# A change to a kernel

A Trainium2 kernel in raw Bass. Each change is traced through the code before it is run; then its result is given, and at the end why.

## The inputs

From the reference program:

~~~python
D_MODEL = 1024
BATCH = 1
SEQ = 512
DEPTH = 2
GRID_W = 64
CTX_LEN = 256
N_AB = (DEPTH + 1) // 2
N_C = DEPTH // 2
A_HEADS = 8
A_KV_HEADS = 2
A_HEAD_DIM = 64
A_WIDTH = A_HEADS * A_HEAD_DIM
A_KV_WIDTH = A_KV_HEADS * A_HEAD_DIM
WINDOW = 128
Q_BLOCK = WINDOW
ROPE_BASE = 10000.0
B_WIDTH = D_MODEL // 2
CONV_W = 3
AB_IN_WIDTH = 2 * A_WIDTH + 2 * A_KV_WIDTH + 4 * B_WIDTH
AB_OUT_WIDTH = A_WIDTH + B_WIDTH
C_HEADS = 8
C_KEY_DIM = 128
C_VAL_DIM = D_MODEL // C_HEADS
C_F_WIDTH = C_HEADS * C_KEY_DIM
C_I_WIDTH = C_HEADS * C_VAL_DIM
C_IN_WIDTH = 3 * C_F_WIDTH + 2 * C_I_WIDTH
CHUNK = 32
DEEPNORM_ALPHA = (2 * DEPTH) ** 0.25
DEEPNORM_BETA = (8 * DEPTH) ** -0.25
LN_EPS = 1e-5
RMS_EPS = 1e-6
N_EVEN = (DEPTH + 1) // 2
N_ODD = DEPTH // 2
HEAD_DIM = 64
ATT_HEADS = D_MODEL // (2 * HEAD_DIM)
ATT_WIDTH = ATT_HEADS * HEAD_DIM
ROPE_DIM = HEAD_DIM // 4
ROPE_THETA = 500000.0
DILATED_BRANCHES = ((128, 1), (512, 4), (2048, 16))
ATT_BLOCK = 128
NEG_INF = -1e30
def setup_inputs(seed=0):
    out = dict(first_inputs(seed))
    for name, value in second_inputs(seed + 1).items():
        if name != "x":
            out[name + "_2"] = value
    return out
def setup_inputs(seed=0):
    import zlib
    import numpy as np
    out = dict(_drawn_inputs(seed))
    spreads = {}
    factors = {'ctx': 3.771,
     'sink_ab': 64.0,
     'gnorm_c': 6.724,
     's5_a_re_2': 200.0,
     'rg_conv_b_2': 3.287,
     'rg_b_r_2': 62.602,
     'rg_b_i_2': 26.327,
     's5_a_im_2': 30.32,
     's5_log_dt_2': 36.08,
     's5_b_re_2': 42.248,
     's5_b_im_2': 40.176,
     's5_c_re_2': 41.632,
     's5_c_im_2': 40.872}
    for name, (base, spread) in spreads.items():
        noise = np.random.default_rng([zlib.crc32(name.encode()), seed]).standard_normal(out[name].shape)
        drawn = base * np.exp(spread * noise) if base else spread * noise
        out[name] = __import__('jax').numpy.asarray(drawn.astype(out[name].dtype))
    for name, factor in factors.items():
        out[name] = (out[name] * factor).astype(out[name].dtype)
    return out
~~~

## The kernel

This version passes the check below. Parts that the changes do not touch are left out, as marked.

~~~python
from contextlib import ExitStack
import numpy as np
import concourse.bass as bass
from concourse import mybir
F32 = mybir.dt.float32
U32 = mybir.dt.uint32
I32 = mybir.dt.int32
ALU = mybir.AluOpType
ACT = mybir.ActivationFunctionType
AX = mybir.AxisListType
P = 128
D = 1024
KD = D // P
L = 512
LC = 256
TL = L // P
TC = LC // P
LT = L + LC
HEADS = 8
# ... lines 20 to 27 left out
WC = 256
WSLOTS = 3
HH = 2
LEVELS = (64, 32, 16, 8, 4, 2, 1)
TWO_PI = 2.0 * np.pi
# ... lines 33 to 39 stand in the diff
        out[name] = (at, at + n)
        at += n
    return out, at
def make_tables():
    lay, width = table_layout()
    t = np.zeros((P, width), np.float32)
    def put(name, a):
        t[:, lay[name][0]:lay[name][1]] = a
# ... lines 48 to 52 left out
    put("win_hi", np.where(i[None, :] <= i[:, None], 0.0, NEG))
    off = 0
    for qt in range(TL):
        q = qt * P + i[:, None]
        k = np.arange((qt + 1) * P)[None, :]
        d = q - k
        n = ((d >= 0) & (d <= 128)).astype(int) + ((d >= 0) & (d % 4 == 0)) + ((d >= 0) & (d % 16 == 0))
        b = np.where(n > 0, 8.0 * np.log(np.maximum(n, 1)), NEG)
# ... lines 61 to 72 stand in the diff
            o = m % period
            if o < used:
# ... lines 75 to 79 left out
    put("rot_ax", rotation(32, 16, 32))
# ... lines 81 to 83 left out
    for p in range(P):
        o = p % DH
        pos = (tok // 64 if o < 32 else tok % 64).astype(np.float32)
# ... lines 87 to 100 left out
def program(nc, a, out, stop=99):
    lay, tw = table_layout()
    ctx = ExitStack()
    with ctx:
        sems = {}
        def sem(name):
            if name not in sems:
                sems[name] = ctx.enter_context(nc.semaphore(name))
            return sems[name]
# ... lines 110 to 116 left out
        def view(at, *dims, name="part"):
            made_views[0] += 1
            t = nc.alloc_sbuf_tensor_at(f"{name}{made_views[0]}", [P, *dims], F32, offset=base + 4 * at)
            return t[(slice(None),) * (1 + len(dims))]
        TAB = view(take_words(tw), tw, name="tables")
        def tab(name, lo=0, hi=None):
            s, e = lay[name]
            return TAB[:, s + lo:(e if hi is None else s + hi)]
        IDENT, ONES = tab("ident"), tab("ones")
        VEC = view(take_words(256), 256, name="vectors")
        MOD = view(take_words(96), 2, 24, 2, name="mods")
        SM = view(take_words(512), 512, name="small")
        bc_at = take_words(2 * D)
# ... lines 130 to 133 left out
        X = view(x_at, 6, D, name="resid")
# ... lines 135 to 143 left out
        filled = sem("psum_filled")
        emptied = {"v": sem("dve_emptied"), "a": sem("act_emptied")}
        units, order, by_engine = {}, [], {"v": 0, "a": 0}
# ... lines 147 to 160 left out
        ACV = view(w + 18192, 2, LT, name="a_conv")
        ROT = view(w + 14608, 2, L, name="rot")
        TAB_FIRST = lay["pick"][1]
# ... lines 164 to 166 left out
        ATMP = view(w + 20240, 2, WC, name="a_tmp")
        SC = view(w + 20752, KD, 32, name="silu_cond")
        PICK = tab("pick")
        assert w + 21008 <= 53100
        hg = [[view(w + 6144 * b + 1536 * k, HH, LT, name=("h_z", "h_t", "h_k", "h_p")[k]) for b in range(2)] for k in range(4)]
        HZ, HT_, HK, HP = hg
# ... lines 173 to 198 stand in the diff
            else:
                share = (2, 2, 2, 1, 0, 2, 1, 0) if len(units) == 5 else (2, 2, 2, 1, 1, 2, 2, 0)
            at = [sum(share[:i]) for i in range(9)]
            return [halves[at[i]:at[i + 1]] for i in range(8)]
# ... lines 203 to 222 left out
        SCOS, SSIN = view(xc, PAIRS, P, name="s_cos"), view(hi_at, PAIRS, P, name="s_sin")
# ... lines 224 to 229 left out
        SCP = [view(w + 11264 + 2560 * i, CH + 1, PAIRS, SC_, name="s_cp") for i in range(2)]
# ... lines 231 to 237 stand in the diff
        SD = view(w + 20992, 16, name="s_d")
        SROW = TAB[:, lv_at:lv_at + P]
        SQ = [TAB[:, lv_at + P + 256 * i:lv_at + P + 256 * (i + 1)].rearrange("p (j c) -> p j c", j=16) for i in range(3)]
        assert w + 21024 <= 53100
        EG = view(ht_at, TL, D, name="e_weighted")
        C_DIAG, N_DIAG = view(w + 19456, TL, P, name="c_diag"), view(w + 20512, TL, P, name="n_diag")
        INV_SQRT_D = 2.0 ** -5
        assert INV_SQRT_D ** 2 * D == 1.0
# ... lines 246 to 300 left out
            def link(self, ins):
                ins.then_inc(self.sem, 1)
                self.n += 1
                self.eng.wait_ge(self.sem, self.n)
        def read_of(label):
            _, e, k = units[label]
            return emptied[e], k
        def product_filled(unit):
            return sem("products_filled"), products[unit] + 1
        def product_emptied(unit):
            return sem("products_emptied"), products[unit] + 1
        def product_bank(unit):
            return obank[products[unit] % 2]
        def fill_of(label):
            return own_fill.get(label, (filled, units[label][0] + 1))
        def bank(label):
            return ring[units[label][0] % 3]
# ... lines 318 to 328 left out
        block = ctx.enter_context(nc.Block())
        V_C, V_CC, V_BADA, V_CONV, V_NPRE, V_NFFN = 0, 8, 16, 64, 76, 92
# ... lines 331 to 343 left out
        def cols(wap, c0, n=WC, k0=0, kt=KD):
            return [(0, n, wap[k0 * P:(k0 + kt) * P, c0:c0 + n].rearrange("(k p) n -> p k n", p=P))]
# ... lines 346 to 411 left out
        HEAD = {"A": (0, 4, 1, 5, 2, 6, 3, 7), "E": tuple(range(HEADS))}
# ... lines 413 to 424 left out
        FILLS = {"A": AB_FILL, "E": E_FILL}
# ... lines 426 to 433 stand in the diff
                n = len(order)
                if n >= 3:
                    e, k = units[order[n - 3]][1:]
                    pe.wait_ge(emptied[e], k)
                by_engine[engine] += 1
                units[label] = (n, engine, by_engine[engine])
                order.append(label)
                return ring[n % 3]
            def chunk(pieces, kt=KD):
                n = len(chunks)
                s = n % WSLOTS
                chunks.append((pieces, kt))
                wcount[s] += 16 * len(pieces)
                pe.wait_ge(wload[s], wcount[s])
                return WR[:, s]
# ... lines 449 to 694 left out
            def head_rows(c):
                wt = a["w_out_ab"][0][:, c * WC:(c + 1) * WC]
# ... lines 697 to 784 left out
            for t in range(TL):
                pe.wait_ge(sem("x1_ready"), t + 1)
                turn_tiles("h1.", X, (t,), "va"[t % 2])
# ... lines 788 to 791 left out
                return
# ... lines 793 to 800 stand in the diff
                product_half(unit, 0)
                product_half(unit, 1)
            def product_half(unit, half):
# ... lines 804 to 810 stand in the diff
                    if n >= 2:
                        pe.wait_ge(sem("products_emptied"), n - 1)
                n = products[unit]
                wv = c_weights[kind, key]
                ps = obank[n % 2]
                if kind in "zq" and part < 2:
# ... lines 817 to 823 left out
                else:
                    t = 2 * part + half
# ... lines 826 to 830 left out
                last.then_inc(sem("products_filled"), 1)
# ... lines 832 to 855 stand in the diff
                pe.wait_ge(sem("s5_dt_rows"), 1)
                ps = take("s5rows", "v")
                pe.transpose(ps[:, 0:64], SROW[0:64, :], IDENT[0:64, 0:64]).then_inc(filled, 1)
# ... lines 859 to 877 left out
            mod_next(15)
# ... lines 879 to 938 stand in the diff
                    if st == LAST and i == 5:
                        s5_rows()
                        turn_heads(0, take("cy0", "v"))
                    elif st == LAST and i == 6:
# ... lines 943 to 949 stand in the diff
            if stop <= 2:
# ... lines 951 to 955 left out
            def s5_turns(label, src, ps0, eng):
# ... lines 957 to 1189 left out
        def _(act):
# ... lines 1191 to 1281 left out
            def attention(kind, PB, PT, scale, sink, between, fill=None):
                n = NT_ATT[kind] * HEADS
                for what, i in att_events(n, FILLS[kind]):
# ... lines 1285 to 1289 left out
                    elif what == "scores":
                        nb = len(att_blocks(kind, qt))
# ... lines 1292 to 1298 left out
                        ins = act.activation(PB[:, i % 2, 0:nb * P], ps[:, 0:nb * P], ACT.Exp,
                                             bias=SM[:, col:col + 1], scale=scale,
# ... lines 1301 to 1306 left out
                    elif what == "turn" and i % 2 == 0:
                        nb = len(att_blocks(kind, qt))
# ... lines 1309 to 1320 left out
            def woven(unit):
# ... lines 1322 to 1327 left out
                elif unit[0] == "x_again":
                    act.wait_ge(*fill_of("bg1.11"))
                    for c in range(4):
                        cs = slice(c * WC, (c + 1) * WC)
                        act.dma_start(X[:, 0:TL, cs], a["x"][0][:, cs].rearrange("(t p) n -> p t n", p=P)).then_inc(sem(f"x_again{c}"), 16)
                elif unit[0] == "ctx_again":
                    act.dma_start(X[:, TL:6, :], a["ctx"][0].rearrange("(t p) n -> p t n", p=P)).then_inc(sem("ctx_again"), 16)
# ... lines 1335 to 1352 left out
            def h1_tile(t):
                act.wait_ge(*fill_of(f"h1.{t}"))
                j = 0 if t < TL else 1
                for k in range(KD):
                    ins = act.activation(HT[:, k, t * P:(t + 1) * P], bank(f"h1.{t}")[:, k * P:(k + 1) * P], ACT.Identity,
                                         bias=MOD[:, 1, k, j:j + 1], scale=MOD[:, 1, 8 + k, j:j + 1])
# ... lines 1359 to 1370 left out
            def take_product(unit):
                kind, k, part = unit
# ... lines 1373 to 1383 left out
                else:
                    if unit == G_UNITS[0]:
                        act.wait_ge(sem("hg_w"), 7 * (LAST - 1))
                    ins = act.activation(CG[k][:, 2 * part:2 * part + 2, :], two, ACT.Silu)
                ins.then_inc(sem("products_emptied"), 1)
            DEC = [SM[:, 128 + 12 * b:140 + 12 * b] for b in range(2)]
            def small_exp(st):
                t = HT_[st % 2]
                act.wait_ge(sem("hg_abs"), st + 1)
                act.activation(t[:, :, :], t[:, :, :], ACT.Exp, scale=-1.0).then_inc(sem("hg_small"), 1)
            def log1p(st):
                t = HT_[st % 2]
                act.wait_ge(sem("hg_small"), st + 1)
                act.activation(t[:, :, :], t[:, :, :], ACT.Ln, bias=ONES[:, 0:1]).then_inc(sem("hg_ln"), 1)
            PL = [SM[:, 352 + 12 * b:364 + 12 * b].rearrange("p (h c) -> p h c", h=HH) for b in range(2)]
# ... lines 1399 to 1422 stand in the diff
            def root(hbs, n):
                ms = SM[:, 160:192].rearrange("p (t h) -> p t h", t=TL)[:, :, HH * hbs.start:HH * hbs.stop]
# ... lines 1425 to 1431 stand in the diff
                for s in range(CH):
                    act.dma_start(SROW[48:64, 32 * s:32 * s + 32], a["s5_d_2"][0].rearrange("(j g) c -> j (g c)", g=2)).then_inc(sem("s5_rows_in"), 16)
            def heads_hi(hb):
                act.wait_ge(*fill_of(f"cy{hb}"))
                act.activation(C_HI[:, HH * hb:HH * hb + HH, :], bank(f"cy{hb}")[:, :].rearrange("p (j t) -> p j t", j=HH),
                               ACT.Copy, scale=GN).then_inc(sem("cy_hi"), 1)
# ... lines 1438 to 1455 left out
            for st, (hb, d) in enumerate(STEPS):
# ... lines 1457 to 1464 left out
                for part, n in enumerate((4 * HH, HH)):
                    act.wait_ge(*fill_of(f"kt{st}.{part}"))
# ... lines 1467 to 1497 left out
            act.wait_ge(*fill_of(f"oi{LAST}"))
# ... lines 1499 to 1708 left out
        def _(dve):
# ... lines 1710 to 1851 left out
            def add_window(qt, scores):
# ... lines 1853 to 1855 left out
                if 0 < qt < TL - 1:
                    both = TAB[:, lay["win_lo"][0]:lay["win_hi"][1]].rearrange("p (b c) -> p b c", c=P)
# ... lines 1858 to 1862 left out
            def attention(kind, PB, PT, scale, sink, finish, fill=None):
                n = NT_ATT[kind] * HEADS
                for what, i in att_events(n, FILLS[kind]):
# ... lines 1866 to 1870 left out
                    elif what == "scores":
                        nb = len(att_blocks(kind, qt))
# ... lines 1873 to 1889 left out
                    elif what == "scale":
                        nb, d0 = len(att_blocks(kind, qt)), 40 + 16 * (qt % 2) + place
# ... lines 1892 to 1902 left out
                    elif what == "turn" and i % 2:
                        nb = len(att_blocks(kind, qt))
# ... lines 1905 to 1908 left out
                        dve.tensor_copy(PT[:, i % 2, 0:nb * P], ps[:, 0:nb * P]).then_inc(emptied["v"], 1)
                    elif what == "finish":
                        qt = i
                        dve.wait_ge(sem(f"{kind}_values"), (qt + 1) * HEADS)
# ... lines 1913 to 1927 left out
            QS = 128.0 ** -0.5
            DEC = [SM[:, 128 + 12 * b:140 + 12 * b].rearrange("p (h c) -> p h c", h=HH) for b in range(2)]
            PL = [SM[:, 352 + 12 * b:364 + 12 * b].rearrange("p (h c) -> p h c", h=HH) for b in range(2)]
            def abs_z(st):
                z = HZ[st % 2]
                dve.wait_ge(*product_emptied(("z", st, 2)))
                dve.scalar_tensor_tensor(out=HT_[st % 2][:, :, :], in0=z[:, :, :], scalar=-1.0, in1=z[:, :, :],
                                         op0=ALU.mult, op1=ALU.max).then_inc(sem("hg_abs"), 1)
            def log_f_and_sums(st):
                b = st % 2
                dve.wait_ge(sem("hg_ln"), st + 1)
# ... lines 1939 to 1960 stand in the diff
                dve.wait_ge(sem("hg_k"), st + 1)
# ... lines 1962 to 2042 stand in the diff
                dve.tensor_copy(SD, bank("s5rows")[:, 48:64]).then_inc(emptied["v"], 1)
                dve.wait_ge(*read_of("s5rows"))
            def normed_heads(hb):
                if hb == 0 or hb == 3:
                    dve.wait_ge(sem("c_root"), 2 if hb else 1)
                    ms = MS[:, :, HH * hb:HH * (hb + 1 if hb else 3)]
                    link(dve.reciprocal(ms, ms))
                dve.wait_ge(*product_emptied(("g", hb, 1)))
# ... lines 2051 to 2057 left out
            def heads_lo(hb):
                dve.wait_ge(sem("cy_hi"), hb + 1)
                dve.scalar_tensor_tensor(out=C_LO[hb][:, :, :], in0=bank(f"cy{hb}")[:, :].rearrange("p (j t) -> p j t", j=HH), scalar=GN,
                                         in1=C_HI[:, HH * hb:HH * hb + HH, :], op0=ALU.mult, op1=ALU.subtract).then_inc(emptied["v"], 1)
                dve.wait_ge(*read_of(f"cy{hb}"))
            MS = SM[:, 160:192].rearrange("p (t h) -> p t h", t=TL)
            abs_z(0)
            log_f_and_sums(0)
# ... lines 2066 to 2090 stand in the diff
                level_scores(st, 3)
                if more:
                    level_operand(7 * st + 5)
                    log_f_and_sums(st + 1)
                else:
                    dve.wait_ge(sem("s5_dt_in"), 16)
                    dve.tensor_copy(SROW[32:48, :].rearrange("j (g p) -> j g p", g=2),
                                    SM[32:48, 240:242].unsqueeze(2).to_broadcast([16, 2, DH])).then_inc(sem("s5_dt_rows"), 1)
# ... lines 2099 to 2111 left out
                    normed_heads(2)
                level_scores(st, 6)
# ... lines 2114 to 2120 stand in the diff
            C3 = TWO_PI - C1 - C2
            PI_ = 3.1415925
# ... lines 2123 to 2439 left out
            def ffn(l, i, count):
# ... lines 2441 to 2446 left out
                for what, half, c in ffn_steps():
# ... lines 2448 to 2466 left out
                    cs = slice(c * 512, (c + 1) * 512)
# ... lines 2468 to 2543 left out
            def out_lo(t):
                dve.wait_ge(sem("rg_out_hi"), t + 1)
                dve.tensor_tensor(R_LO[:, t, :], RM[:, t, :], R_HI[:, t, :], ALU.subtract).then_inc(sem("rg_out_lo"), 1)
            for t in range(8):
                if t == 2:
                    slot, kt, w_hi, _, _, _, done, count_ = splits[split_no["om0.0"]]
                    dve.wait_ge(done, count_)
                    dve.tensor_tensor(W_LO[slot][:, 0:kt, :], WR[:, slot, 0:kt, :], w_hi[:, 0:kt, :], ALU.subtract).then_inc(sem("w_lo_v"), 1)
# ... lines 2552 to 2564 left out
        @block.gpsimd
# ... lines 2566 to 2581 stand in the diff
                    made["lo"] += 1
# ... lines 2583 to 2586 left out
                    pool.tensor_tensor(W_LO[slot][:, 0:kt, :], WR[:, slot, 0:kt, :], w_hi[:, 0:kt, :], ALU.subtract).then_inc(sem("w_lo"), 1)
            lo_upto("q0")
            for i in range(2 * KD):
                t0, t1 = ((0, L), (L, LT))[i // KD]
                pool.wait_ge(sem("h_hi"), i + 1)
                pool.tensor_tensor(H_LO[:, i % KD, t0:t1], HT[:, i % KD, t0:t1], H_HI[:, i % KD, t0:t1], ALU.subtract).then_inc(sem("h_lo"), 1)
            lo_upto("bg1")
            for qt in range(6):
# ... lines 2595 to 2600 left out
                pool.tensor_tensor(Y_LO[:, :, ts], AY[:, :, ts], Y_HI[:, :, ts], ALU.subtract).then_inc(sem("y_lo"), 1)
# ... lines 2602 to 2632 left out
            def s5_tables():
# ... lines 2634 to 2653 left out
                doubled(slice(8, PAIRS), 6).then_inc(sem("s5_tables"), 1)
                pool.wait_ge(sem("s5_tables"), 1)
            def x_lo_parts(index):
                for t in range(TL):
                    ts = slice(t * P, (t + 1) * P)
                    pool.wait_ge(sem("x_hi"), TL * index + t + 1)
                    pool.tensor_tensor(X_LO[:, :, ts], NT[:, :, ts], X_HI[:, :, ts], ALU.subtract).then_inc(sem("x_lo"), 1)
            def ffn(l):
# ... lines 2662 to 2668 left out
                at = 0
# ... lines 2670 to 2715 left out
~~~

## The check

Each version is built for the chip and then run in the instruction-level simulator with its race detector on. The run must end, and the outputs must be finite and agree with the reference within bounds. A version can fail by a data race, a semaphore race, a deadlock, NaN or inf, wrong values, a read of memory that it has not written, or a refusal by the build. The simulator fills memory that was never written with NaN and refuses most reads of bytes that still belong to an earlier tile.

## Change 1, to the kernel above

~~~diff
--- before.py
+++ after.py
@@ -33,7 +33,7 @@
 MAGIC = 12582912.0
 def table_layout():
     sizes = [("ident", P), ("ones", P), ("pick", 2), ("win_lo", P), ("win_hi", P), ("dil", 1280),
-             ("lv_f", 64 * len(LEVELS)), ("lv_b", 64 * len(LEVELS)), ("rot_ax", P), ("rot_pt", P),
+             ("lv", P * len(LEVELS)), ("rot_ax", P), ("rot_pt", P),
              ("cos_ax", L), ("sin_ax", L), ("chunk", L), ("cols", 6)]
     at, out = 0, {}
     for name, n in sizes:
@@ -61,12 +61,9 @@
         t[:, lay["dil"][0] + off:lay["dil"][0] + off + (qt + 1) * P] = b
         off += (qt + 1) * P
     for li, h in enumerate(LEVELS):
-        right = np.array([c for c in range(P) if (c // h) % 2 == 1])
-        left = np.array([c for c in range(P) if (c // h) % 2 == 0])
-        f = (i[:, None] // (2 * h) == right[None, :] // (2 * h)) & ((i[:, None] // h) % 2 == 0)
-        b = (i[:, None] // (2 * h) == left[None, :] // (2 * h)) & ((i[:, None] // h) % 2 == 1)
-        t[:, lay["lv_f"][0] + 64 * li:lay["lv_f"][0] + 64 * li + 64] = f
-        t[:, lay["lv_b"][0] + 64 * li:lay["lv_b"][0] + 64 * li + 64] = b
+        block, side = i // (2 * h), i // h
+        met = (block[:, None] == block[None, :]) & (side[:, None] != side[None, :])
+        t[:, lay["lv"][0] + P * li:lay["lv"][0] + P * li + P] = met
     def rotation(period, half, used):
         r = np.zeros((P, P), np.float32)
         for m in range(P):
@@ -173,26 +170,29 @@
         HW = [view(w + 12288 + 1024 * b, HH, L, name="h_w") for b in range(2)]
         HQ = [view(w + 14336 + 1024 * b, HH, L, name="h_q") for b in range(2)]
         HI = [view(w + 16384 + 1536 * b, 6, HH * P, name="h_i") for b in range(2)]
-        HSC = [view(at, TL * HH, P, name="h_scores") for at in (bc_at, w + 19456)]
+        HSC = [view(bc_at + L * b, TL, P, name="h_scores") for b in range(2)]
+        HKS = view(w + 19456, L, name="h_keys")
+        HK_SIDES = [[view(w + 6144 * b + 3072, HH, LT + h, name="h_k") for h in LEVELS] for b in range(2)]
+        HP_REFS = [view(w + 6144 * b + 4608, HH, LT + 1, name="h_p") for b in range(2)]
         xc = x_at + 4 * D
-        HS = view(xc, 5, HH, P, name="h_states")
+        HS = view(xc, 5, 2, P, name="h_states")
         HKT = [view(gt_at + D, 4 * HH, P, name="h_kt"), view(xc + 1280, HH, P, name="h_kt")]
         HO = view(hi_at, TL, D, name="h_out")
         CG = [view(at, TL, WC, name="c_gate") for at in (w + 14336, w + 16384, w, w + 1024)]
-        HSQ = view(bc_at + D, TL, WC, name="h_sq")
+        HSQ = view(bc_at + D, TL, P, name="h_sq")
         GN = SM[:, 376:377]
         assert w + 20480 <= 53100, free
-        STEPS = [(hb, d) for hb in range(HEADS // HH) for d in range(2)]
+        STEPS = [(hb, j) for hb in range(HEADS // HH) for j in range(HH)]
         LAST = len(STEPS) - 1
         G_UNITS = [("g", c, part) for c in range(4) for part in range(2)]
         products = {}
         def c_slots(st):
-            hb, d = STEPS[st]
+            hb, j = STEPS[st]
             units = [("z", st + 1, part) for part in range(3)] if st + 1 < len(STEPS) else []
             if hb + 1 < HEADS // HH:
-                units += [("iq"[d == 0], hb + 1, part) for part in range(2 if d == 0 else 3)]
+                units += [("iq"[j == 0], hb + 1, part) for part in range(2 if j == 0 else 3)]
             else:
-                units += G_UNITS[3:] if d else G_UNITS[:3]
+                units += G_UNITS[3:] if j else G_UNITS[:3]
             halves = [unit + (half,) for unit in units for half in range(2)]
             if st == LAST:
                 share = (2, 2, 2, 2, 2, 0, 0, 0)
@@ -231,7 +231,7 @@
         SDG = view(w + 10240, PAIRS, SC_, name="s_dg")
         SBRAW = [view(w + 17408 + 256 * i, 16, 16, name="s_br") for i in range(2)]
         SCRAW = [view(w + 17920 + 256 * i, 4, DH, name="s_cr") for i in range(2)]
-        lv_at = lay["lv_f"][0]
+        lv_at = lay["lv"][0]
         ST3 = view(w + 9728, PAIRS, SC_, name="s_t")
         ST4 = TAB[:, lv_at + P:lv_at + P + 512].rearrange("p (j c) -> p j c", j=16)
         SPR = view(w + 20480, 32, 16, name="s_par")
@@ -426,8 +426,7 @@
         def hg_seq(d):
             c, l = [TL, TL + 1], list(range(TL))
             return c + l if d == 0 else c[::-1] + l[::-1]
-        def pos(ap, n, h, side):
-            return ap.rearrange("p g (b s h) -> p g b s h", s=2, h=h)[:, :, :, side, :]
+        SEQ = [hg_seq(d) for d in range(2)]
         @block.tensor
         def _(pe):
             def take(label, engine):
@@ -793,8 +792,12 @@
             pe.wait_ge(*read_of("h1.2"))
             pe.wait_ge(*read_of("h1.3"))
             wc = a["w_in_c"][0]
-            C_COLS = {"z": lambda key: 1024 * (1 + key % 2) + (key // 2) * WC, "q": lambda key: key * WC,
-                      "i": lambda key: 3072 + key * WC, "g": lambda key: 4096 + key * WC}
+            C_COLS = {"q": 0, "i": 3072, "g": 4096}
+            def c_pieces(kind, key):
+                if kind == "z":
+                    return [(d * P, P, wc[:, 1024 * (1 + d) + key * P:1024 * (1 + d) + (key + 1) * P]
+                             .rearrange("(k p) n -> p k n", p=P)) for d in range(2)]
+                return cols(wc, C_COLS[kind] + key * WC)
             C_PARTS = {"z": 3, "q": 2, "i": 3, "g": 2}
             c_weights, c_release = {}, {}
             def product(unit):
@@ -804,7 +807,7 @@
                 kind, key, part = unit
                 if half == 0:
                     if part == 0:
-                        c_weights[kind, key] = chunk(cols(wc, C_COLS[kind](key)))
+                        c_weights[kind, key] = chunk(c_pieces(kind, key))
                         c_release[kind, key] = len(released)
                         released.append((None, 0))
                     n = products[unit] = len(products)
@@ -832,24 +835,28 @@
                 if part == C_PARTS[kind] - 1:
                     released[c_release[kind, key]] = (sem("products_filled"), n + 1)
             def levels(st, i):
-                d = STEPS[st][1]
                 pe.wait_ge(sem("hg_w"), 7 * st + i + 1)
                 ps = take(f"lv{st}.{i}", "v")
                 W = HW[(7 * st + i) % 2]
-                for j in range(TL * HH):
-                    c4, h = divmod(j, HH)
-                    wt = W[:, h, c4 * P:(c4 + 1) * P]
-                    rv = wt.rearrange("p (b s h) -> p b s h", s=2, h=LEVELS[i])
-                    last = pe.matmul(ps[:, j * 64:(j + 1) * 64], wt, rv[:, :, 1 - d, :], start=True, stop=True)
+                for c in range(TL):
+                    cs = slice(c * P, (c + 1) * P)
+                    last = pe.matmul(ps[:, cs], W[:, 0, cs], W[:, 1, cs], start=True, stop=True)
                 last.then_inc(filled, 1)
-            def inside(hb):
+            def across(st, c, o, stop):
+                b, cs = st % 2, slice(c * P, (c + 1) * P)
+                for d in range(2):
+                    last = pe.matmul(o, HT_[b][:, d, cs], HS[:, SEQ[d].index(c) - 1, d, :], start=d == 0, stop=stop and d == 1)
+                return last
+            def inside(st, whole):
+                hb, j = STEPS[st]
                 I_ = HI[hb % 2]
-                pe.wait_ge(*read_of(f"lv{2 * hb + 1}.6"))
-                ps = take(f"oo{hb}", "v")
-                for j in range(TL * HH):
-                    ch, h = divmod(j, HH)
-                    last = pe.matmul(ps[:, j * P:(j + 1) * P], HSC[hb % 2][:, j, :], I_[:, ch, h * P:(h + 1) * P],
-                                     start=True, stop=True)
+                pe.wait_ge(*read_of(f"lv{st}.6"))
+                ps = take(f"oo{st}", "v")
+                for c in range(TL):
+                    o = ps[:, c * P:(c + 1) * P]
+                    if whole:
+                        across(st, c, o, False)
+                    last = pe.matmul(o, HSC[st % 2][:, c, :], I_[:, c, j * P:(j + 1) * P], start=not whole, stop=True)
                 last.then_inc(filled, 1)
             def s5_rows():
                 pe.wait_ge(sem("s5_rows_in"), 16 * (2 + CH))
@@ -879,60 +886,55 @@
             product(("i", 0, 1))
             product(("i", 0, 2))
             mod_turn(1, 11)
-            for st, (hb, d) in enumerate(STEPS):
+            for st, (hb, hj) in enumerate(STEPS):
                 b, q = st % 2, hb % 2
                 Q_, I_ = HQ[q], HI[q]
-                seq = hg_seq(d)
                 slots = c_slots(st)
                 def between(i):
                     for kind, key, part, half in slots[i]:
                         product_half((kind, key, part), half)
                 pe.wait_ge(sem("hg_ks"), st + 1)
-                for part, chs in enumerate((seq[0:4], seq[4:5])):
+                for part, js in enumerate((range(0, 4), range(4, 5))):
                     ps = take(f"kt{st}.{part}", "a")
-                    for j, ch in enumerate(chs):
-                        for h in range(HH):
-                            o = (HH * j + h) * P
-                            last = pe.transpose(ps[:, o:o + P], HZ[b][:, h, ch * P:(ch + 1) * P], IDENT)
+                    for j in js:
+                        for d in range(2):
+                            o, ch = (2 * (j - js[0]) + d) * P, SEQ[d][j]
+                            last = pe.transpose(ps[:, o:o + P], HZ[b][:, d, ch * P:(ch + 1) * P], IDENT)
                     last.then_inc(filled, 1)
                 levels(st, 0)
                 if st == 0:
                     gate_row(1, 0)
                 between(0)
-                if d == 0 and hb:
-                    inside(hb - 1)
+                if st:
+                    inside(st - 1, True)
                 pe.wait_ge(*product_emptied(("i", hb, 2)))
-                for part, chs in enumerate((seq[0:4], seq[4:5])):
+                for part, js in enumerate((range(0, 4), range(4, 5))):
                     pe.wait_ge(*read_of(f"kt{st}.{part}"))
                     ps = take(f"su{st}.{part}", "v")
-                    for j, ch in enumerate(chs):
-                        for h in range(HH):
-                            o = (HH * j + h) * P
-                            last = pe.matmul(ps[:, o:o + P], HKT[part][:, HH * j + h, :], I_[:, ch, h * P:(h + 1) * P],
+                    for j in js:
+                        for d in range(2):
+                            o, ch = (2 * (j - js[0]) + d) * P, SEQ[d][j]
+                            last = pe.matmul(ps[:, o:o + P], HKT[part][:, 2 * (j - js[0]) + d, :], I_[:, ch, hj * P:(hj + 1) * P],
                                              start=True, stop=True)
                     last.then_inc(filled, 1)
-                if d:
-                    pe.wait_ge(*product_emptied(("q", hb, 1)))
-                    pe.wait_ge(sem("hg_k_both"), hb + 1)
-                    ps = take(f"dg{st}", "v")
-                    for j in range(TL * HH):
-                        ch, h = divmod(j, HH)
-                        last = pe.matmul(ps[:, j * P:(j + 1) * P], HK[0][:, h, ch * P:(ch + 1) * P],
-                                         Q_[:, h, ch * P:(ch + 1) * P], start=True, stop=True)
-                    last.then_inc(filled, 1)
+                pe.wait_ge(*product_emptied(("q", hb, 1)))
+                pe.wait_ge(sem("hg_k_both"), st + 1)
+                ps = take(f"dg{st}", "v")
+                for c in range(TL):
+                    cs = slice(c * P, (c + 1) * P)
+                    last = pe.matmul(ps[:, cs], HKS[:, cs], Q_[:, hj, cs], start=True, stop=True)
+                last.then_inc(filled, 1)
                 levels(st, 1)
                 between(1)
                 levels(st, 2)
                 between(2)
                 pe.wait_ge(sem("hg_qi"), st + 1)
                 pe.wait_ge(*read_of(f"su{st}.1"))
-                ps = take(f"oi{st}", "v")
-                for j in range(2, 6):
-                    for h in range(HH):
-                        o = seq[j] * WC + h * P
-                        last = pe.matmul(ps[:, o:o + P], HT_[b][:, h, seq[j] * P:(seq[j] + 1) * P], HS[:, j - 1, h, :],
-                                         start=True, stop=True)
-                last.then_inc(filled, 1)
+                if st == LAST:
+                    ps = take(f"oi{st}", "v")
+                    for c in range(TL):
+                        last = across(st, c, ps[:, c * P:(c + 1) * P], True)
+                    last.then_inc(filled, 1)
                 for i in range(3, 7):
                     levels(st, i)
                     between(i)
@@ -943,7 +945,7 @@
                         turn_heads(1, take("cy1", "v"))
                         turn_heads(2, take("cy2", "v"))
                 between(7)
-            inside(HEADS // HH - 1)
+            inside(LAST, False)
             last_heads = take("cy3", "v")
             out_wide("y1", a["w_out_c"][0], C_HI, lambda y, ts: C_LO[y // HH][:, y % HH, ts], rows_ready=lambda y: read_of(f"cy{y // HH}"),
                      before=(6, lambda: turn_heads(3, last_heads)))
@@ -1399,24 +1401,21 @@
             def keys(st):
                 if st >= 2:
                     act.wait_ge(sem("hg_w"), 7 * (st - 1))
-                if st >= 2 and st % 2 == 0:
-                    act.wait_ge(*fill_of(f"dg{st - 1}"))
                 act.wait_ge(*product_emptied(("z", st, 2)))
                 act.activation(HK[st % 2][:, :, :], HZ[st % 2][:, :, :], ACT.Sigmoid, scale=-1.0).then_inc(sem("hg_k"), 1)
             def state_factors(st):
-                b, d = st % 2, STEPS[st][1]
+                b = st % 2
                 act.wait_ge(sem("hg_sums"), st + 1)
                 act.activation(DEC[b], DEC[b], ACT.Exp)
-                if d:
-                    act.activation(HZ[b][:, :, :], HP[b][:, :, :], ACT.Exp)
+                act.activation(HZ[b][:, 1, :], HP[b][:, 1, :], ACT.Exp)
                 act.wait_ge(sem("hg_k"), st + 1)
-                for h in range(HH):
-                    for c in range(TL if d else TL + TC):
-                        cs = slice(c * P, (c + 1) * P)
-                        last = act.activation((HT_ if d else HZ)[b][:, h, cs], HP[b][:, h, cs], ACT.Exp, scale=-1.0, bias=PL[b][:, h, c:c + 1])
-                if d == 0:
-                    last = act.activation(HT_[b][:, :, 0:L], HP[b][:, :, 0:L], ACT.Exp)
-                last.then_inc(sem("hg_exps"), 1)
+                for c in range(TL + TC):
+                    cs = slice(c * P, (c + 1) * P)
+                    act.activation(HZ[b][:, 0, cs], HP[b][:, 0, cs], ACT.Exp, scale=-1.0, bias=PL[b][:, 0, c:c + 1])
+                for c in range(TL):
+                    cs = slice(c * P, (c + 1) * P)
+                    act.activation(HT_[b][:, 1, cs], HP[b][:, 1, cs], ACT.Exp, scale=-1.0, bias=PL[b][:, 1, c:c + 1])
+                act.activation(HT_[b][:, 0, 0:L], HP[b][:, 0, 0:L], ACT.Exp).then_inc(sem("hg_exps"), 1)
             def level_exp(g):
                 act.wait_ge(sem("hg_warg"), g + 1)
                 act.activation(HW[g % 2][:, :, :], HW[g % 2][:, :, :], ACT.Exp).then_inc(sem("hg_wexp"), 1)
@@ -1425,7 +1424,7 @@
                 act.wait_ge(sem("c_ms"), n)
                 act.activation(ms, ms, ACT.Sqrt, scale=1.0 / P, bias=EPS_RMS).then_inc(sem("c_root"), 1)
             def s5_row_loads():
-                act.wait_ge(*read_of(f"lv{LAST - 1}.6"))
+                act.wait_ge(*read_of(f"lv{LAST}.0"))
                 act.dma_start(SM[32:48, 240:242], a["s5_log_dt_2"][0].rearrange("(j g) -> j g", g=2)).then_inc(sem("s5_dt_in"), 16)
                 act.dma_start(SROW[0:16, :], a["s5_a_re_2"][0].rearrange("(j g) p -> j (g p)", g=2)).then_inc(sem("s5_rows_in"), 16)
                 act.dma_start(SROW[16:32, :], a["s5_a_im_2"][0].rearrange("(j g) p -> j (g p)", g=2)).then_inc(sem("s5_rows_in"), 16)
@@ -1939,22 +1938,16 @@
                 dve.scalar_tensor_tensor(out=HT_[b][:, :, :], in0=HZ[b][:, :, :], scalar=0.0, in1=HT_[b][:, :, :],
                                          op0=ALU.min, op1=ALU.subtract).then_inc(sem("hg_lf"), 1)
                 dve.wait_ge(sem("hg_lf"), st + 1)
-                ends = [v[:, :, :].rearrange("p h (c t) -> p h c t", t=P)[:, :, :, P - 1] for v in (HP[b], HT_[b])]
-                if STEPS[st][1] == 0:
-                    for h in range(HH):
-                        dve.tensor_tensor_scan(HP[b][:, h, 0:L], tab("chunk"), HT_[b][:, h, 0:L], 0.0, ALU.mult, ALU.add)
-                        last = dve.tensor_tensor_scan(HP[b][:, h, L:LT], tab("chunk", 0, LC), HT_[b][:, h, L:LT], 0.0, ALU.mult, ALU.add)
-                    link(last)
-                    link(dve.tensor_copy(PL[b], ends[0]))
-                else:
-                    if st == 1:
-                        dve.memset(HP[b][:, :, 0:1], 0.0)
-                        link(dve.memset(HP[b][:, :, L:L + 1], 0.0))
-                    for h in range(HH):
-                        dve.tensor_tensor_scan(HP[b][:, h, 1:L], HT_[b][:, h, 0:L - 1], tab("chunk", 1, L), 0.0, ALU.add, ALU.mult)
-                        last = dve.tensor_tensor_scan(HP[b][:, h, L + 1:LT], HT_[b][:, h, L:LT - 1], tab("chunk", 1, LC), 0.0, ALU.add, ALU.mult)
-                    link(last)
-                    link(dve.tensor_tensor(PL[b], ends[0], ends[1], ALU.add))
+                if st < 2:
+                    dve.memset(HP[b][:, 1, 0:1], 0.0)
+                    link(dve.memset(HP[b][:, 1, L:L + 1], 0.0))
+                dve.tensor_tensor_scan(HP[b][:, 0, 0:L], tab("chunk"), HT_[b][:, 0, 0:L], 0.0, ALU.mult, ALU.add)
+                dve.tensor_tensor_scan(HP[b][:, 0, L:LT], tab("chunk", 0, LC), HT_[b][:, 0, L:LT], 0.0, ALU.mult, ALU.add)
+                dve.tensor_tensor_scan(HP[b][:, 1, 1:L], HT_[b][:, 1, 0:L - 1], tab("chunk", 1, L), 0.0, ALU.add, ALU.mult)
+                link(dve.tensor_tensor_scan(HP[b][:, 1, L + 1:LT], HT_[b][:, 1, L:LT - 1], tab("chunk", 1, LC), 0.0, ALU.add, ALU.mult))
+                ends = lambda v, d: v[:, d, :].rearrange("p (c t) -> p c t", t=P)[:, :, P - 1]
+                dve.tensor_copy(PL[b][:, 0, :], ends(HP[b], 0))
+                link(dve.tensor_tensor(PL[b][:, 1, :], ends(HP[b], 1), ends(HT_[b], 1), ALU.add))
                 dve.tensor_copy(DEC[b], PL[b]).then_inc(sem("hg_sums"), 1)
             def state_operands(st):
                 b = st % 2
@@ -1962,81 +1955,75 @@
                 dve.wait_ge(sem("hg_exps"), st + 1)
                 dve.tensor_tensor(HZ[b][:, :, :], HZ[b][:, :, :], HK[b][:, :, :], ALU.mult).then_inc(sem("hg_ks"), 1)
             def query_operand(st):
-                b, q = st % 2, STEPS[st][0] % 2
-                dve.wait_ge(*product_emptied(("q", STEPS[st][0], 1)))
-                dve.tensor_tensor(HT_[b][:, :, 0:L], HT_[b][:, :, 0:L], HQ[q][:, :, :], ALU.mult).then_inc(sem("hg_qi"), 1)
+                b, (hb, j) = st % 2, STEPS[st]
+                dve.wait_ge(*product_emptied(("q", hb, 1)))
+                both = HQ[hb % 2][:, j, :].unsqueeze(1).to_broadcast([P, 2, L])
+                dve.tensor_tensor(HT_[b][:, :, 0:L], HT_[b][:, :, 0:L], both, ALU.mult).then_inc(sem("hg_qi"), 1)
             def level_operand(g):
                 st, li = divmod(g, 7)
-                hb, d = STEPS[st]
+                hb, j = STEPS[st]
+                h2 = LEVELS[li]
                 dve.wait_ge(sem("hg_wexp"), g + 1)
-                w4 = HW[g % 2][:, :, :].rearrange("p g (b s h) -> p g b s h", s=2, h=LEVELS[li])
-                for side in range(2):
-                    f = (HK[st % 2] if side == d else HQ[hb % 2])[:, :, 0:L]
-                    f4 = f.rearrange("p g (b s h) -> p g b s h", s=2, h=LEVELS[li])
-                    last = dve.tensor_tensor(w4[:, :, :, side, :], w4[:, :, :, side, :], f4[:, :, :, side, :], ALU.mult)
-                last.then_inc(sem("hg_w"), 1)
+                W = HW[g % 2]
+                keys = HK_SIDES[st % 2][li][:, :, 0:L].rearrange("p x (b s h) -> p x b s h", s=2, h=h2)[:, :, :, 0, :]
+                ws = W[:, 0, :].rearrange("p (b x h) -> p x b h", x=2, h=h2)
+                dve.tensor_tensor(ws, ws, keys, ALU.mult)
+                dve.tensor_tensor(W[:, 1, :], W[:, 1, :], HQ[hb % 2][:, j, :], ALU.mult).then_inc(sem("hg_w"), 1)
             def diagonal(st):
                 dve.wait_ge(*fill_of(f"dg{st}"))
-                src = bank(f"dg{st}")[:, :].rearrange("p (j c) -> p j c", j=TL * HH)
-                own = IDENT.bitcast(U32).unsqueeze(1).to_broadcast([P, TL * HH, P])
-                dve.copy_predicated(HSC[STEPS[st][0] % 2][:, :, :], own, src).then_inc(emptied["v"], 1)
+                src = bank(f"dg{st}")[:, 0:L].rearrange("p (j c) -> p j c", j=TL)
+                own = IDENT.bitcast(U32).unsqueeze(1).to_broadcast([P, TL, P])
+                dve.copy_predicated(HSC[st % 2][:, :, :], own, src).then_inc(emptied["v"], 1)
                 dve.wait_ge(*read_of(f"dg{st}"))
-            def keys_of_both(hb):
-                k0, k1 = HK[0][:, :, 0:L], HK[1][:, :, 0:L]
-                dve.wait_ge(sem("hg_k"), 2 * hb + 2)
-                dve.tensor_tensor(k0, k0, k1, ALU.add).then_inc(sem("hg_k_both"), 1)
+            def keys_of_both(st):
+                b = st % 2
+                dve.wait_ge(sem("hg_k"), st + 1)
+                dve.tensor_tensor(HKS, HK[b][:, 0, 0:L], HK[b][:, 1, 0:L], ALU.add).then_inc(sem("hg_k_both"), 1)
             def level_scores(st, i):
-                hb, d = STEPS[st]
                 dve.wait_ge(*fill_of(f"lv{st}.{i}"))
-                h2 = LEVELS[i]
-                nb = 64 // h2
-                m = tab("lv_f" if d == 0 else "lv_b", 64 * i, 64 * i + 64).bitcast(U32)
-                m = m.rearrange("p (b h) -> p b h", h=h2).unsqueeze(1).to_broadcast([P, TL * HH, nb, h2])
-                o = HSC[hb % 2][:, :, :].rearrange("p j (b s h) -> p j b s h", s=2, h=h2)[:, :, :, 1 - d, :]
-                ps = bank(f"lv{st}.{i}")[:, 0:512].rearrange("p (j b h) -> p j b h", j=TL * HH, h=h2)
-                dve.copy_predicated(o, m, ps).then_inc(emptied["v"], 1)
+                m = tab("lv", P * i, P * i + P).bitcast(U32).unsqueeze(1).to_broadcast([P, TL, P])
+                ps = bank(f"lv{st}.{i}")[:, 0:L].rearrange("p (j c) -> p j c", j=TL)
+                dve.copy_predicated(HSC[st % 2][:, :, :], m, ps).then_inc(emptied["v"], 1)
                 dve.wait_ge(*read_of(f"lv{st}.{i}"))
             def states(st):
-                b, seq = st % 2, hg_seq(STEPS[st][1])
+                b = st % 2
                 for part, js in enumerate((range(0, 4), range(4, 5))):
                     label = f"su{st}.{part}"
                     dve.wait_ge(*fill_of(label))
                     ps = bank(label)
                     for j in js:
-                        o = HH * (j - js[0]) * P
+                        o = 2 * (j - js[0]) * P
                         if j == 0:
-                            link(dve.tensor_copy(HS[:, 0], ps[:, 0:WC].rearrange("p (h c) -> p h c", h=HH)))
+                            link(dve.tensor_copy(HS[:, 0], ps[:, 0:2 * P].rearrange("p (h c) -> p h c", h=2)))
                             continue
-                        for h in range(HH):
-                            ins = dve.scalar_tensor_tensor(out=HS[:, j, h, :], in0=HS[:, j - 1, h, :], scalar=DEC[b][:, h, seq[j]:seq[j] + 1],
-                                                           in1=ps[:, o + h * P:o + (h + 1) * P], op0=ALU.mult, op1=ALU.add)
+                        for d in range(2):
+                            ins = dve.scalar_tensor_tensor(out=HS[:, j, d, :], in0=HS[:, j - 1, d, :], scalar=DEC[b][:, d, SEQ[d][j]:SEQ[d][j] + 1],
+                                                           in1=ps[:, o + d * P:o + (d + 1) * P], op0=ALU.mult, op1=ALU.add)
                         if j == js[-1]:
                             ins.then_inc(emptied["v"], 1)
                             dve.wait_ge(*read_of(label))
                         else:
                             link(ins)
             def across(st):
-                hb, d = STEPS[st]
                 dve.wait_ge(*fill_of(f"oi{st}"))
-                o = HO[:, :, hb * WC:(hb + 1) * WC]
-                ps = bank(f"oi{st}")[:, :].rearrange("p (t c) -> p t c", t=TL)
-                if d == 0:
+                ps = bank(f"oi{st}")[:, 0:L].rearrange("p (t c) -> p t c", t=TL)
+                dve.tensor_scalar(HO[:, :, st * P:(st + 1) * P], ps, QS, None, ALU.mult).then_inc(emptied["v"], 1)
+                dve.wait_ge(*read_of(f"oi{st}"))
+            def inside(st, whole):
+                dve.wait_ge(*fill_of(f"oo{st}"))
+                o = HO[:, :, st * P:(st + 1) * P]
+                ps = bank(f"oo{st}")[:, 0:L].rearrange("p (t c) -> p t c", t=TL)
+                if whole:
                     dve.tensor_scalar(o, ps, QS, None, ALU.mult).then_inc(emptied["v"], 1)
                 else:
                     dve.scalar_tensor_tensor(out=o, in0=ps, scalar=QS, in1=o, op0=ALU.mult, op1=ALU.add).then_inc(emptied["v"], 1)
-                dve.wait_ge(*read_of(f"oi{st}"))
-            def inside(hb):
-                dve.wait_ge(*fill_of(f"oo{hb}"))
-                o = HO[:, :, hb * WC:(hb + 1) * WC]
-                dve.scalar_tensor_tensor(out=o, in0=bank(f"oo{hb}")[:, :].rearrange("p (t c) -> p t c", t=TL), scalar=QS, in1=o,
-                                         op0=ALU.mult, op1=ALU.add).then_inc(emptied["v"], 1)
-                dve.wait_ge(*read_of(f"oo{hb}"))
+                dve.wait_ge(*read_of(f"oo{st}"))
                 link(dve.tensor_tensor(HSQ, o, o, ALU.mult))
-                ins = dve.tensor_reduce(MS[:, :, HH * hb:HH * hb + HH], HSQ.rearrange("p t (h c) -> p t h c", h=HH), AX.X, ALU.add)
-                if hb < 2:
+                ins = dve.tensor_reduce(MS[:, :, st:st + 1], HSQ, AX.X, ALU.add)
+                if st in (5, LAST):
+                    ins.then_inc(sem("c_ms"), 1)
+                else:
                     link(ins)
-                else:
-                    ins.then_inc(sem("c_ms"), 1)
             def s5_row_columns():
                 dve.wait_ge(*fill_of("s5rows"))
                 link(dve.tensor_copy(SPR[:, 0:3, :], bank("s5rows")[:, 0:48].rearrange("p (k j) -> p k j", k=3)))
@@ -2066,25 +2053,24 @@
             state_operands(0)
             dve.wait_ge(*read_of("mod1.11"))
             gate_diag(1, 0)
-            for st, (hb, d) in enumerate(STEPS):
+            for st, (hb, _) in enumerate(STEPS):
                 more = st + 1 < len(STEPS)
                 dve.wait_ge(*product_emptied(("q", hb, 1)))
                 level_operand(7 * st)
                 level_operand(7 * st + 1)
-                if d:
-                    keys_of_both(hb)
+                keys_of_both(st)
                 level_scores(st, 0)
-                if d == 0 and hb:
-                    inside(hb - 1)
+                if st:
+                    inside(st - 1, True)
                 query_operand(st)
                 states(st)
-                if d:
-                    diagonal(st)
+                diagonal(st)
                 level_operand(7 * st + 2)
                 level_scores(st, 1)
                 level_operand(7 * st + 3)
                 level_scores(st, 2)
-                across(st)
+                if st == LAST:
+                    across(st)
                 if more:
                     abs_z(st + 1)
                 level_operand(7 * st + 4)
@@ -2114,7 +2100,7 @@
                 if not more:
                     heads_lo(1)
                     heads_lo(2)
-            inside(HEADS // HH - 1)
+            inside(LAST, False)
             normed_heads(3)
             heads_lo(3)
             C1, C2 = 6.28125, 0.0019340515136718750
@@ -2566,16 +2552,17 @@
         def _(pool):
             def level_args(g):
                 st, li = divmod(g, 7)
-                d, h2 = STEPS[st][1], LEVELS[li]
+                h2 = LEVELS[li]
                 if g >= 2:
                     pool.wait_ge(*fill_of(f"lv{(g - 2) // 7}.{(g - 2) % 7}"))
                 n = L // (2 * h2)
-                p4 = HP[st % 2][:, :, 0:L].rearrange("p g (b s h) -> p g b s h", s=2, h=h2)
-                w4 = HW[g % 2][:, :, :].rearrange("p g (b s h) -> p g b s h", s=2, h=h2)
-                ref = p4[:, :, :, 0, h2 - 1:h2] if d == 0 else p4[:, :, :, 1, 0:1]
-                ref = ref.to_broadcast([P, HH, n, h2])
-                pool.tensor_tensor(w4[:, :, :, 0, :], ref, p4[:, :, :, 0, :], ALU.subtract)
-                pool.tensor_tensor(w4[:, :, :, 1, :], p4[:, :, :, 1, :], ref, ALU.subtract).then_inc(sem("hg_warg"), 1)
+                p4 = HP[st % 2][:, :, 0:L].rearrange("p x (b s h) -> p x b s h", s=2, h=h2)
+                w4 = HW[g % 2][:, :, :].rearrange("p x (b s h) -> p x b s h", s=2, h=h2)
+                refs = HP_REFS[st % 2][:, :, h2 - 1:L:2 * h2].unsqueeze(3)
+                ref = lambda d: refs[:, d].to_broadcast([P, n, h2])
+                pool.tensor_tensor(w4[:, :, :, 0, :], refs.to_broadcast([P, 2, n, h2]), p4[:, :, :, 0, :], ALU.subtract)
+                pool.tensor_tensor(w4[:, 0, :, 1, :], p4[:, 1, :, 1, :], ref(1), ALU.subtract)
+                pool.tensor_tensor(w4[:, 1, :, 1, :], p4[:, 0, :, 1, :], ref(0), ALU.subtract).then_inc(sem("hg_warg"), 1)
             def lo_upto(name):
                 while made["lo"] <= split_no[name]:
                     i = made["lo"]
~~~

### Trace

1. Hunks in order.
- Tables: "lv_f"+"lv_b" (64·7·2 = 896 words) become "lv" (128·7 = 896); the masks become `met`.
- Views: HSC to `bc_at + L*b`, new HKS at w+19456, HK_SIDES, HP_REFS, HS, HSQ; STEPS and `c_slots` go by head.
- `lv_at` reads the key "lv"; `pos` removed; SEQ added.
- PE: `c_pieces`, `levels`, `across`, `inside`, kt/su/dg/oo/oi.
- ACT: `keys` loses its dg wait; `state_factors`; `s5_row_loads` waits for lv7.0.
- DVE: scans, `query_operand`, `level_operand`, `diagonal`, `keys_of_both`, `level_scores`, `states`, `across`, `inside`, loop order.
- Pool: `level_args`.

2. Does the merged mask cover HSC? Level 64 takes pairs on opposite halves of 128, level 1 takes neighbours. Any s≠t in a chunk splits at exactly one level, and `diagonal` writes s=t through IDENT. All 4·128 columns of `HSC[st % 2]` are therefore written every step before `inside`.

3. Shifted references. `HP_REFS` has row length LT+1 = 769, so its row 1 column x is HP row 1 column x+1. The slice `h2 - 1:L:2 * h2` gives 63,191,319,447 for h=64 (n=4) and 256 entries for h=1 (n=256). Row 0 reads P0[h-1]; row 1 reads P1[h], the first right element, as the old d=1 code did. The largest row 1 offset stays far below 1536 words, so only HP's bytes are read, written by the scans and memsets.

4. Arguments. W row 0 left = ref0−P0 (forward keys), row 0 right = P1−ref1 (backward keys); row 1 left = ref1−P1 (backward queries), row 1 right = P0−ref0 (forward queries). Log factors are at most 0, so every argument is nonpositive up to rounding and Exp stays finite, including in products that the mask discards. The Pool instructions use SBUF only.

5. `HK_SIDES` row length LT+h: row 0 side 0 gives HK[0] left; row 1 side 0 gives HK[1] at h+2hb, the right side. `ws` rearranged "p (b x h) -> p x b h" has x=0 left, x=1 right. Shapes are [P,2,n,h] on both sides. Row 1 gets HQ over all L. The last row 1 word read is below 768+64+512 = 1344, inside HK.

6. Scores: `matmul(ps[:, cs], W[:, 0, cs], W[:, 1, cs])` gives [s,t], which `inside` uses as stationary with values [s,v]. Orientation holds.

7. Scans. At st 0 and 1, `HP[b][:, 1, 0:1]` and `[L:L+1]` are zeroed and linked; the row 1 scans write from 1 and L+1. Later steps never overwrite those two columns. PL row 0 is copied without its own link, but the following op on the same strict-FIFO engine is linked before DEC reads PL. Row 1 adds the last log factor for the exclusive sum. `state_factors` forms exp(PL−P0) and exp(P1) in HZ, exp(P0) and exp(PL−P1) in HT_, matching the old per-direction forms.

8. z weights: piece d lands at d·128 and reads column 1024(1+d)+128·st. For st=7 the second piece ends at 3072, where "i" begins. `chunk` counts 16·2 for two pieces, as it does for any piece list. Half 0/1 becomes direction 0/1.

9. PSUM order. DVE takes per middle step: lv0, oo(st−1), su0, su1, dg, lv1, lv2, lv3..6. DVE empties: `level_scores(st, 0)`, `inside`, `states`, `diagonal`, then the rest. Step 0 lacks oo on both; step 7 adds oi after lv2 on both, then oo7 after the loop. The counts behind `read_of` agree. Ring waits look back three takes: dg waits for oo, lv1 for su0, lv2 for su1, each emptied without needing the later take.

10. Accumulation. In `inside(…, True)` the three products into one 128-column span are start, no start, no start, then the next span begins. `first_mm` clears written bits of the whole bank, but the earlier span is already finished, and the Trainium skill's PSUM page says only bits, not data, are cleared. With `whole` false, `start` is True.

11. Delayed across. Does oo(st−1), issued in step st, still find HT_ and HS of st−1? `inside(st - 1, True)` on DVE waits for its fill before `states(st)` overwrites HS and before `abs_z(st + 1)` writes HT_[(st−1)%2]. HSC of that parity is written only in step st+1. Indices: SEQ[0]=[4,5,0,1,2,3] gives HS 1..4 for c=0..3, SEQ[1]=[5,4,3,2,1,0] gives 4..1. All exist.

12. CG[3] (w+1024 to w+2048) overlaps HT_[0] at w+1536, and oo6 reads HT_[0] in step 7. The ten halves at step 7 go two per slot: slot 0 is g1.1, and g3 comes in slots 3 and 4. PE issues oo6 after slot 0, so ACT's wait for the g3 product implies oo6 completed, since matmuls complete in program order. CG[1] over HI[0]: g1.0 fills after oo5. HI/HQ refills for hb+1 likewise follow the last reader.

13. `keys` without the dg wait: PE now reads HKS, not HK. Step st−2 reads of HK by DVE finish before hg_w reaches 7(st−1). HKS is rewritten only after `diagonal` waited for the previous dg.

14. HKS at w+19456 is first written in step 0, while the old tenant HSC[1] began in step 2. Could `gate_diag(1, 0)` keep its operand there until `gate_row(1, 0)`, issued after lv0.0? Its lines are left out; C_DIAG shares the address. Nothing printed makes this a conflict.

15. SROW now covers exactly level 0's mask (128 words), and ACT waits for `read_of(f"lv{LAST}.0")` before loading. Levels 1..6 start at lv_at+128, and the printed `s5_row_columns` writes only SPR and SD. Whether that ACT wait stands ahead of the level 0 or 1 exponentials of step 7 would decide a deadlock; the call is left out.

16. c_ms: 1 after st 5, in step 6 as before; 2 after LAST. MS column 6 is disjoint from the root over columns 0..5. `tensor_reduce` output [P,4,1] keeps one element per reduced row of [P,4,128]. LAST: `across` writes HO, waits, and `inside` adds.

17. Weighing: no printed line yields a fault. The residual risks are the hidden call place of step 15 and the hidden operand of step 14. The riskiest new access is oo(st−1) reading HT_ and HS one step late, closed by `dve.wait_ge(*fill_of(f"oo{st}"))` ahead of `states` and `abs_z`. The forecast is a pass.

Verdict before the run: it passes the check (chance of passing: 77 in 100).

### Result

The version read memory that it had not written, or went out of bounds.

~~~text
RuntimeError: Attempt to read data for sbuf tensor h_p55_103 (id: 60) accessed memory that's potentially conflicting with
  - h_p30_78 (line 116, 
~~~

## Trying a fix

The message refuses a read through `h_p55_103` because its bytes may conflict with `h_p30_78`; the rest is cut. Counting the `view` calls, `HP_REFS[b]` is made 25 places after `HP[b]`, and 55 - 30 = 25. The scans and memsets write P through `HP[b]`. `level_args` then reads `refs = HP_REFS[st % 2]...`, a second tensor laid over the same bytes, which therefore still belong to the writing tensor. Steps 3 and 5 of the trace checked the addresses, not the owner. The change's line `HP_REFS = [...]` set it off, and `HK_SIDES` repeats the slip for keys that ACT writes through `HK`. A repair must read each through its writing tensor. Flattening `HP` into rows of 769 words would need 1538 of 1536 words, so each direction is sliced separately, with its one-word or h-word shift.

~~~diff
--- before.py
+++ after.py
@@ -173,6 +173,4 @@
         HSC = [view(bc_at + L * b, TL, P, name="h_scores") for b in range(2)]
         HKS = view(w + 19456, L, name="h_keys")
-        HK_SIDES = [[view(w + 6144 * b + 3072, HH, LT + h, name="h_k") for h in LEVELS] for b in range(2)]
-        HP_REFS = [view(w + 6144 * b + 4608, HH, LT + 1, name="h_p") for b in range(2)]
         xc = x_at + 4 * D
         HS = view(xc, 5, 2, P, name="h_states")
@@ -1966,7 +1964,8 @@
                 dve.wait_ge(sem("hg_wexp"), g + 1)
                 W = HW[g % 2]
-                keys = HK_SIDES[st % 2][li][:, :, 0:L].rearrange("p x (b s h) -> p x b s h", s=2, h=h2)[:, :, :, 0, :]
-                ws = W[:, 0, :].rearrange("p (b x h) -> p x b h", x=2, h=h2)
-                dve.tensor_tensor(ws, ws, keys, ALU.mult)
+                for d in range(2):
+                    keys = HK[st % 2][:, d, 0:L].rearrange("p (b s h) -> p b s h", s=2, h=h2)[:, :, d, :]
+                    ws = W[:, 0, :].rearrange("p (b s h) -> p b s h", s=2, h=h2)[:, :, d, :]
+                    dve.tensor_tensor(ws, ws, keys, ALU.mult)
                 dve.tensor_tensor(W[:, 1, :], W[:, 1, :], HQ[hb % 2][:, j, :], ALU.mult).then_inc(sem("hg_w"), 1)
             def diagonal(st):
@@ -2559,7 +2558,7 @@
                 p4 = HP[st % 2][:, :, 0:L].rearrange("p x (b s h) -> p x b s h", s=2, h=h2)
                 w4 = HW[g % 2][:, :, :].rearrange("p x (b s h) -> p x b s h", s=2, h=h2)
-                refs = HP_REFS[st % 2][:, :, h2 - 1:L:2 * h2].unsqueeze(3)
-                ref = lambda d: refs[:, d].to_broadcast([P, n, h2])
-                pool.tensor_tensor(w4[:, :, :, 0, :], refs.to_broadcast([P, 2, n, h2]), p4[:, :, :, 0, :], ALU.subtract)
+                ref = lambda d: HP[st % 2][:, d, h2 - 1 + d:L:2 * h2].unsqueeze(2).to_broadcast([P, n, h2])
+                for d in range(2):
+                    pool.tensor_tensor(w4[:, d, :, 0, :], ref(d), p4[:, d, :, 0, :], ALU.subtract)
                 pool.tensor_tensor(w4[:, 0, :, 1, :], p4[:, 1, :, 1, :], ref(1), ALU.subtract)
                 pool.tensor_tensor(w4[:, 1, :, 1, :], p4[:, 0, :, 1, :], ref(0), ALU.subtract).then_inc(sem("hg_warg"), 1)
~~~

References and side keys now come through `HP` and `HK`, the tensors that their writers name, so neither alias remains. For h=64 the reference columns are 63, 191, 319, 447 and 64, 192, 320, 448; for h=1 each slice has 256 entries, so the shapes match n. The semaphore counts are unchanged, since only the last instruction of each group increments. The remaining risks are the left-out place of `s5_row_loads` and any fault beyond step 0 that the early refusal hid. A pass is likelier than not. Chance of passing: 79 in 100.

The patched version passed the check.

The run confirms that no refused read remains when `HP` and `HK` serve their own readers; the patched version was not run on a chip. The same bytes are read, so the patch only quiets the check. It gives up the joint two-direction instruction: each level takes one more Pool and one more DVE instruction. No run tested either hunk alone.

## Why change 1 failed

The check refuses most reads through one SBUF tensor while the bytes still belong to another, even at the right addresses. `view` calls `nc.alloc_sbuf_tensor_at` each time, so each call makes a new tensor, while the bytes still belong to the tensor through which they were written. Before the change, `level_args` and `level_operand` sliced `HP` and `HK` themselves, the tensors that the scans and ACT write. By the address arithmetic the failing version reads the intended bytes on a chip, and only the checker objects.

The trace in hindsight. Step 3 went wrong. It showed that `HP_REFS[st % 2][:, :, h2 - 1:L:2 * h2]` stays inside HP and closed with "only HP's bytes are read, written by the scans and memsets", as if the right bytes sufficed. The printed call of `alloc_sbuf_tensor_at` in `view`, with the check's refusal of bytes that still belong to an earlier tile, showed the fault before the run.

Step 5 made the same omission for `HK_SIDES`. Step 17 then named the late oo read as the riskiest new access and claimed that no printed line yields a fault, although these two sets of views were the only ones in the change that are read and never written. The address arithmetic of steps 3 and 5 recounts correctly, and the patched version passed with the late oo read of step 11 unchanged.

To carry over. When a change adds an overlapping `view` to read an existing buffer, at the same or another row pitch, check that the bytes are written through the same allocated tensor, not just at the same addresses; shifted forms must be cut from the tensor that the writer names.
